# A change to a kernel

A Trainium2 kernel in raw Bass. Each change is traced through the code before it is run; then its result is given, and at the end why.

## The inputs

From the reference program:

~~~python
D_MODEL = 1024
BATCH = 1
SEQ = 256
DEPTH = 2
N_MIXERS = 2
N_RWKV_LAYERS = (DEPTH + 1) // 2
N_DSA_LAYERS = DEPTH // 2
N_META = 16
D_FF = 2816
NORM_EPS = 1e-6
HEAD_DIM = 64
ROPE_DIM = HEAD_DIM // 4
ROPE_THETA = 500000.0
RWKV_HEADS = D_MODEL // HEAD_DIM
D_DECAY_LORA = 64
D_AAA_LORA = 64
D_GATE_LORA = 160
RWKV_LN_EPS = 64e-5
ATT_HEADS = D_MODEL // HEAD_DIM
ATT_KV_HEADS = 4
ATT_GROUP = ATT_HEADS // ATT_KV_HEADS
IDX_HEADS = 8
IDX_DIM = 64
TOPK_MAX = 256
Q_BLOCK = 128
ATT_Q_W = ATT_HEADS * HEAD_DIM
ATT_KV_W = ATT_KV_HEADS * HEAD_DIM
IDX_Q_W = IDX_HEADS * IDX_DIM
ATT_SPLITS = (ATT_Q_W, ATT_Q_W + ATT_KV_W, ATT_Q_W + 2 * ATT_KV_W,
              ATT_Q_W + 2 * ATT_KV_W + IDX_Q_W, ATT_Q_W + 2 * ATT_KV_W + IDX_Q_W + IDX_DIM)
ATT_IN_W = ATT_Q_W + 2 * ATT_KV_W + IDX_Q_W + IDX_DIM + IDX_HEADS
DEPTH_2 = 1
RET_HEADS = 4
RET_DV = D_MODEL // RET_HEADS
RET_DK = RET_DV // 2
RET_CHUNK = 128
SC_WIDTH = D_MODEL
CONV_WIDTH = 3
NSA_DH = 64
WINDOW = 512
def setup_inputs(seed=0):
    out = dict(first_inputs(seed))
    for name, value in second_inputs(seed + 1).items():
        if name != "x":
            out[name + "_2"] = value
    return out
def setup_inputs(seed=0):
    import zlib
    import numpy as np
    out = dict(_drawn_inputs(seed))
    spreads = {}
    factors = {'rk_w1': 2.879,
     'rk_w2': 3.019,
     'rk_k_k': 2.696,
     'at_q_g': 8.0,
     'at_k_g': 8.0,
     'attn_norm_w_2': 3.171,
     'ret_norm_w_2': 39.097,
     'nsa_cmp_pos_2': 200.0,
     'ffn_norm_w_2': 15.925,
     'final_norm_w_2': 20.354,
     'nsa_cmp_w1_2': 3.472,
     'nsa_cmp_w2_2': 3.124}
    for name, (base, spread) in spreads.items():
        noise = np.random.default_rng([zlib.crc32(name.encode()), seed]).standard_normal(out[name].shape)
        drawn = base * np.exp(spread * noise) if base else spread * noise
        out[name] = __import__('jax').numpy.asarray(drawn.astype(out[name].dtype))
    for name, factor in factors.items():
        out[name] = (out[name] * factor).astype(out[name].dtype)
    return out
~~~

## The kernel

This version passes the check below. Parts that the changes do not touch are left out, as marked.

~~~python
from contextlib import ExitStack
import numpy as np
import concourse.bass as bass
from concourse import mybir
ALU = mybir.AluOpType
ACT = mybir.ActivationFunctionType
F32 = mybir.dt.float32
F32R = mybir.dt.float32r
AX_X = mybir.AxisListType.X
P = 128
D = 1024
DT = D // P
SEQ = 256
N_META = 16
T = SEQ + N_META
CHUNKS = [(0, N_META), (N_META, P), (N_META + P, P)]
HD = 64
FF = 2816
FT = FF // P
N_CMP = 15
RING = 4
PER = 16
HALF = PER // 2
SPLIT_RING = 4
# ... lines 25 to 50 left out
    for first, taken in (("rk_r", TIME_MIX), ("ret_in", MIXER)):
# ... lines 52 to 55 left out
PLAN = [STAGES[i] for i in ORDER]
# ... lines 57 to 64 left out
PLAN_STARTS, N_SLOTS = stage_starts()
# ... lines 66 to 71 left out
def source_slot(number):
    first = PLAN_STARTS[[name for name, _, _ in PLAN].index("at_in")]
# ... lines 74 to 81 left out
for _n, _c in (("norm", 48), ("mix", 48), ("w0", 8), ("a0", 8), ("k_k", 8), ("k_a", 8), ("r_k", 8),
               ("lnx_g", 8), ("lnx_b", 8), ("q_g", 1), ("k_g", 1), ("norm2", 8), ("ret_norm", 8),
               ("sc_conv", 24), ("cmp_pos", 32), ("ffn_norm2", 8), ("ffn_conv", 132), ("final", 8)):
    _param(_n, _c)
N_PARAM = sum(c for _, c in PARAMS.values())
# ... lines 87 to 99 stand in the diff
    r = np.arange(P)
    c["ident"][:] = np.eye(P)
    c["ones"][:] = 1
    c["head_ones"][:] = (r[:, None] // HD == r[None, :] // HD)
    for name, width, half in (("rope_swap", HD, 8), ("ret_swap", P, 64)):
        for base in range(0, P, width):
# ... lines 106 to 116 left out
    for t0, _ in CHUNKS:
        c["reset"][:, t0] = 0
    inv = (np.float32(500000.0) ** (-np.arange(0, 16, 2, dtype=np.float32) / 16)).astype(np.float32)
# ... lines 120 to 127 left out
    for n, (t0, size) in enumerate(CHUNKS):
        c["causal"][:, n] = np.arange(T)[None] <= t0 + r[:, None]
    c["neg"][:] = (c["causal"] - 1) * -NEG
    for n in range(2):
# ... lines 132 to 138 stand in the diff
def retention_decay():
    gamma = np.log1p(-(2.0 ** (-5.0 - np.arange(4))))
# ... lines 141 to 144 left out
def build(nc, stream, x_in, params, consts, decay, out):
    with ExitStack() as ctx:
# ... lines 147 to 150 left out
        S = Semaphores()
# ... lines 152 to 156 left out
        X = at_next("X", [P, DT, T])
        wring = at_next("wring", [P, RING, PER * P])
        par = at_next("par", [P, N_PARAM])
        con = at_next("con", [P, N_CONST])
        rms = at_next("rms", [P, 2, T])
# ... lines 162 to 166 left out
        group = at_next("group", [P, 9664])
        in_high = at_next("in_high", [P, DT, T], F32R)
        in_low = at_next("in_low", [P, DT, T], F32R)
        alone = place[0]
        AL = at_next("AL", [P, 80, T])
        H, T0, T1, T2, A = (AL[:, at:to, :] for at, to in ((0, 8), (8, 16), (16, 24), (24, 32), (32, 80)))
        place[0] = alone + DT * T * 4
        out_high = at_next("out_high", [P, DT, T], F32R)
# ... lines 175 to 178 left out
        normed = at_next("normed", [P, DT, T])
        silu_out = at_next("silu_out", [P, 2, T])
        hidden = at_next("hidden", [P, 2, T])
        conv_out = at_next("conv_out", [P, 2, 2, T])
        def at_unit(name, first, count, dtype=F32):
# ... lines 184 to 190 stand in the diff
        y_high, y_low = at_unit("y_high", 57, 8, F32R), at_unit("y_low", 65, 8, F32R)
        mix_high, mix_low = at_unit("mix_high", 0, 8, F32R), at_unit("mix_low", 8, 8, F32R)
        ps = ctx.enter_context(nc.psum_tensor("ps", [P, 8, 512], F32))
# ... lines 194 to 197 left out
        def param(name, n=0):
            at = PARAMS[name][0] + 8 * n
            return par[:, at:at + 8]
# ... lines 201 to 203 left out
        def eps(n):
            at = CONSTS["eps"][0] + n
            return con[:, at:at + 1]
        def carve(owner, *shapes):
            at, views = 0, []
            for shape in shapes:
                n = int(np.prod(shape))
                v = owner[:, at:at + n]
                if len(shape) == 2:
                    v = v.rearrange("p (a b) -> p a b", a=shape[0])
                if len(shape) == 3:
                    v = v.rearrange("p (a b c) -> p a b c", a=shape[0], b=shape[1])
                if len(shape) == 4:
                    v = v.rearrange("p (a b c d) -> p a b c d", a=shape[0], b=shape[1], c=shape[2])
                views.append(v)
                at += n
            assert at <= owner.shape[1], at
            return views
        ident, ones, head_ones = const("ident"), const("ones"), const("head_ones")
        rope_swap, ret_swap, level, tri = const("rope_swap"), const("ret_swap"), const("level"), const("tri")
# ... lines 224 to 226 left out
        DECAY = float(np.exp(-0.5))
# ... lines 228 to 247 left out
        rk_lora = rms
        (rk_head_rows,) = carve(group[:, 2 * SPLIT_RING * HALF * P:], (DT, 2, HD))
# ... lines 250 to 256 stand in the diff
        (ns_blk_k,) = carve(group[:, 2 * SPLIT_RING * HALF * P:], (16, 4 * N_CMP))
        (ns_blk_v,) = carve(U[:, 81:85, :].rearrange("p a t -> p (a t)"), (16, 4 * N_CMP))
# ... lines 259 to 271 stand in the diff
            for c in range(2):
                keys = (c + 1) * P
# ... lines 274 to 284 stand in the diff
        def beside(host, guest):
            due = next(guest, None)
            for done, _ in enumerate(host):
# ... lines 288 to 292 left out
        TB = slice(N_META, T)
# ... lines 294 to 305 left out
        BANK = []
        tiles_before, act_before, dve_before, owners = [], [], [], []
        n_act = n_dve = 2
        for name, kt, nt in PLAN:
# ... lines 310 to 312 left out
            for i in range(nt):
# ... lines 314 to 323 left out
                if by == "act":
                    n_act += 1
                    owners.append(("act_emptied", n_act))
                else:
                    n_dve += 1
# ... lines 329 to 334 stand in the diff
            return [i for i, s in enumerate(PLAN) if s[0] == name][nth]
        def tiles_done(name, nth=0):
            s = stage_number(name, nth)
            return tiles_before[s] + PLAN[s][2]
        def emptied(name, i):
            sem, value = owners[tiles_before[stage_number(name)] + i]
# ... lines 341 to 354 stand in the diff
                name = "slots_used" if n in WHOLE_SLOTS else "slots_split"
# ... lines 356 to 379 left out
        def _(pe):
# ... lines 381 to 474 left out
            def feed_forward(f, size=T, tokens=slice(0, T)):
                s = FFN_STAGES[f]
                base, a, d = tiles_before[s], act_before[s], dve_before[s]
                conv = PLAN[s][0] == "ffn2"
                for tile in range(base, base + 4):
                    if tile >= 4:
                        bank_free(tile)
                def pair(turn, p):
                    for half in range(2):
                        if conv:
                            value, step, name = d + 2 * (p - 2) + half + 1, 2 * RING, "dve_emptied"
                        elif half == 0:
                            value, step, name = a + p - 1, RING, "act_emptied"
                        else:
                            value, step, name = d + p - 1, RING, "dve_emptied"
                        pe.wait_ge(S[name], value if turn is None else turn * step + value)
                        there = None
                        if p == half == 0:
                            there = lambda k: pe.wait_ge(S["in_split"], DT * SPLIT_NORMS.index(FFN_NORMS[f]) + k + 1)
# ... lines 494 to 499 stand in the diff
                    pair(None, p)
                with pe.Fori(0, FT // RING) as turn:
                    for p in range(alone, alone + RING):
                        pair(turn, p)
                next_half[0] = half_at(PLAN_STARTS[s + 1])
                s += 1
                for i in range(DT):
                    tile = tiles_before[s] + i
                    bank_free(tile)
                    split_out_tile(BANK[tile], PLAN_STARTS[s] + i * FT, FT,
                                   lambda k: hid_high[:, k, tokens], lambda k: hid_low[:, k, tokens], None, size,
                                   (lambda k: pe.wait_ge(S["hidden_split"], FT * f + k + 1)) if i == 0 else None)
                    if i >= 2 and BEFORE_NORM.index(s) != 6:
                        norm_sum(BEFORE_NORM.index(s), i - 2, size)
# ... lines 514 to 518 left out
            def norm_sums(n, size=T, first=DT - 2):
                for k in range(first, DT):
                    norm_sum(n, k, size)
# ... lines 522 to 656 left out
            def rk_beside(g):
# ... lines 658 to 697 left out
                if g:
                    yield 26
                    rk_mean(before)
                    yield 30
# ... lines 702 to 711 stand in the diff
            linear("rk_w2", lambda k: rk_lora[:, 0, :])
            linear("rk_a1", lambda k: T1[:, k, :], before_k=lambda k: pe.wait_ge(S["rk_mixed_a"], k + 1))
# ... lines 714 to 761 left out
            gate = linear_by_two("rk_g2", lambda k: rk_lora[:, k, :])
# ... lines 763 to 771 left out
            next(gate)
            rk_variance(3)
            for _ in gate:
# ... lines 775 to 783 stand in the diff
                return split_tiles("at_in", lambda k: in_high[:, k, :], lambda k: in_low[:, k, :], T,
                                   lambda k: pe.wait_ge(S["in_split"], DT * SPLIT_NORMS.index(4) + k + 1))
# ... lines 786 to 871 left out
            def ds_turn(n, g, c, t0, keys, parts):
# ... lines 873 to 875 left out
                for kc, (k0, KC, _) in enumerate(parts):
                    for h in range(4):
                        mm = pe.transpose(ps[0:KC, 4 + kc, h * P:(h + 1) * P], at_p[:, n % 2, h, k0:k0 + KC], ident)
                mm.then_inc(S["ds_turned_probs"], 1)
            def ds_values(n, g, c, t0, keys, parts):
# ... lines 881 to 891 stand in the diff
            for m in range(len(DSA_STEPS) + 2):
# ... lines 893 to 896 left out
                if 1 <= m <= len(DSA_STEPS):
# ... lines 898 to 904 stand in the diff
                there = lambda k: pe.wait_ge(S["in_split"], DT * SPLIT_NORMS.index(6) + k + 1)
                return split_tiles(name, lambda k: in_high[:, k, TB], lambda k: in_low[:, k, TB], SEQ,
# ... lines 907 to 961 left out
            def nsa():
# ... lines 963 to 978 left out
                def values(n, g, c, *rest):
                    pe.wait_ge(S["ns_probs_copied"], n + 1)
                    if n > 2:
# ... lines 982 to 991 stand in the diff
                    yield nsa_tick(3 * m)
# ... lines 993 to 1043 left out
            norm_sums(8, SEQ)
        @block.scalar
# ... lines 1046 to 1051 stand in the diff
                    tile = tiles_before[s] + i
                    act.wait_ge(S["linear_ready"], tile + 1)
                    kw = {} if bias is None else {"bias": bias[:, i:i + 1]}
                    act.activation(put(i), ps[:, BANK[tile], 0:size], func(i), **kw).then_inc(S["act_emptied"], 1)
            squared = [0]
            def square(k):
                n, k = divmod(k, DT)
# ... lines 1059 to 1073 stand in the diff
            def high_part(half, turn=None):
                number, h = SPLIT_SLOTS[half // 2], half % 2
                slot, value = number % RING, 16 * (number // RING + 1)
                if h == 0:
                    act.wait_ge(S[f"slot{slot}_loaded"], value if turn is None else turn * 16 + value)
                if half >= SPLIT_RING:
                    value = half - SPLIT_RING + 2
                    act.wait_ge(S["halves_used"], value if turn is None else turn * 2 * RING + value)
                copy(w_high[:, half % SPLIT_RING, :], wring[:, slot, h * HALF * P:(h + 1) * HALF * P]
                     ).then_inc(S["w_high_ready"], 1)
            def high_parts(f, i, turn=None):
                for h in range(2):
                    high_part(half_at(PLAN_STARTS[FFN_STAGES[f]]) + 2 * i + h, turn)
# ... lines 1087 to 1093 left out
            def split_tiles(name, put=None, func=lambda i: ACT.Copy, size=T):
# ... lines 1095 to 1098 left out
                for i in range(PLAN[s][2]):
# ... lines 1100 to 1103 left out
                    if put and owners[tile][0] == "act_emptied":
                        act.wait_ge(S["linear_ready"], tile + 1)
                        act.activation(put(i), ps[:, BANK[tile], 0:size], func(i)).then_inc(S["act_emptied"], 1)
                    yield i
            def split_linear(name, put=None, func=lambda i: ACT.Copy, size=T):
                for _ in split_tiles(name, put, func, size):
                    pass
            def input_high(n, tokens, source):
                for k in range(DT):
                    act.wait_ge(S["normed_ready"], DT * SPLIT_NORMS.index(n) + k + 1)
                    copy(in_high[:, k, tokens], source[:, k, tokens]).then_inc(S["in_high_ready"], 1)
            def feed_forward(f, size=T, tokens=slice(0, T)):
# ... lines 1116 to 1123 stand in the diff
                    at = bass.ds(turn * RING + p, 1) if turn is not None else slice(p, p + 1)
                    copy(hid_high[:, at, TB], ps[:, 5 + p % 2:6 + p % 2, SEQ:2 * SEQ]
                         ).then_inc(S["hidden_high_ready"], 1)
                def pair(turn, p):
                    after = lambda value, step: value if turn is None else turn * step + value
                    if conv:
                        at = PARAMS["ffn_conv"][0]
                        for half in range(2):
# ... lines 1132 to 1135 left out
                            if half == 0 and (turn is not None or p >= 2):
                                act.wait_ge(S["hidden_ready"], after(p - 1, RING))
                            act.wait_ge(S["linear_ready"], after(base + 2 * p + half + 1, 2 * RING))
                            act.activation(conv_out[:, p % 2, half, TB], ps[:, (base + 2 * p + half) % 4, 0:SEQ],
                                           ACT.Copy, scale=tap).then_inc(S["conv_scaled"], 1)
                        if turn is not None or p >= 1:
                            hidden_high(turn, p - 1)
                        high_parts(f, p + 2, turn)
                        act.wait_ge(S["dve_emptied"], after(d + 2 * p + 1, 2 * RING))
# ... lines 1145 to 1151 stand in the diff
                        high_parts(f, p + 2, turn)
                alone = FT % RING
# ... lines 1154 to 1194 left out
            def rk_high(*tiles):
                for k in tiles:
# ... lines 1197 to 1205 stand in the diff
            linear("rk_w2", lambda i: A[:, 24 + i, :], lambda i: ACT.Sigmoid, param("w0"))
            def finished(name, i):
                tile = tiles_before[stage_number(name)] + i
                act.wait_ge(S["linear_ready"], tile + 1)
                return ps[:, BANK[tile], 0:T]
            def mixed_high(name, high, low, *tiles):
                for k in tiles:
                    act.wait_ge(S["rk_mixed_" + name], k + 1)
                    copy(high[:, k, :], low[:, k, :]).then_inc(S["rk_high"], 1)
# ... lines 1215 to 1289 left out
                    act.wait_ge(S["linear_ready"], tile + 1)
# ... lines 1291 to 1301 left out
            def dsa_index():
                yield 9
                act.wait_ge(S["ds_wi_turned"], 1)
                for n in range(2):
                    ins = copy(ds_wi[:, n, :], ps[:, 3, n * P:n * P + 8], 8 ** -0.5 * HD ** -0.5)
                ins.then_inc(S["ds_wi_copied"], 1)
# ... lines 1308 to 1315 left out
                act.activation(T2[:, 3, :], ps[:, 3, 0:T], ACT.Sqrt, bias=eps(EPS_RMS), scale=1.0 / HD
                               ).then_inc(S["ds_k_rooted"], 1)
# ... lines 1318 to 1324 stand in the diff
                yield 19
# ... lines 1326 to 1329 left out
            act.activation(ds_rms, ps[:, 3, 0:32].rearrange("p (n h) -> p n h", n=2), ACT.Sqrt, bias=eps(EPS_RMS),
                           scale=1.0 / HD).then_inc(S["ds_q_rooted"], 1)
            def ds_exponentials(n, g, c, t0, keys, parts):
                act.wait_ge(S["ds_max"], n + 1)
                for h in range(4):
                    row = at_p[:, n % 2, h, 0:keys]
                    ins = act.activation(row, row, ACT.Exp, bias=at_max[:, n % 2, h:h + 1],
                                         scale=ds_inv[:, c, 4 * g + h:4 * g + h + 1],
                                         accum_out=at_sum[:, n % 2, h:h + 1])
                ins.then_inc(S["ds_exp"], 1)
            def ds_copies(n, g, c, t0, keys, parts):
                act.wait_ge(S["ds_turned_probs"], n + 1)
                for kc, (k0, KC, _) in enumerate(parts):
                    ins = copy(at_pt[0:KC, kc, :, :], ps[0:KC, 4 + kc, :].rearrange("p (a t) -> p a t", a=4))
# ... lines 1344 to 1352 stand in the diff
                if m >= 2:
                    ds_o_copy(*DSA_STEPS[m - 2])
# ... lines 1355 to 1365 left out
            def retention():
# ... lines 1367 to 1380 left out
                for k in range(DT):
                    yield 44 + k
                    act.wait_ge(S["ret_y_ready"], k + 1)
                    copy(y_high[:, k, :], ret_o[:, k, :]).then_inc(S["ret_high"], 1)
            def mixer_inputs():
# ... lines 1386 to 1389 left out
                yield from split_tiles("nsa_in", unit, lambda i: ACT.Sigmoid if i == 28 else ACT.Copy, SEQ)
            beside(mixer_inputs(), retention())
# ... lines 1392 to 1398 stand in the diff
            begin("ret_mg")
# ... lines 1400 to 1407 stand in the diff
                    for q in range(4):
                        row = ns_p[:, n % 2, q, 0:keys.shape[1]]
                        ins = act.activation(row, row, ACT.Exp, bias=ns_max[:, n % 2, q:q + 1],
                                             accum_out=ns_sum[:, n % 2, q:q + 1])
                    ins.then_inc(S["ns_exp"], 1)
                def copies(n, g, c, branch, keys, bias, parts):
                    act.wait_ge(S["ns_turned_probs"], n + 1)
                    for kc, (k0, KC, _) in enumerate(parts):
                        ins = copy(ns_pt[branch][0:KC, kc, :, :], ps[0:KC, 5 + kc, :].rearrange("p (a t) -> p a t", a=4))
# ... lines 1417 to 1424 stand in the diff
                for m in range(count + 2):
# ... lines 1426 to 1434 left out
                act.wait_ge(S["linear_ready"], tiles_done("sc_out"))
# ... lines 1436 to 1438 left out
            def gate(name, i, before):
                act.wait_ge(*before)
                tile = tiles_before[stage_number(name)] + i
                act.wait_ge(S["linear_ready"], tile + 1)
                copy(gates[:, i, :], ps[:, BANK[tile], 0:SEQ]).then_inc(S["act_emptied"], 1)
# ... lines 1444 to 1508 left out
        def _(dve):
            def tt(o, a, b, op):
                return dve.tensor_tensor(o, a, b, op)
            def stt(o, a, scalar, b, op0, op1):
                return dve.scalar_tensor_tensor(out=o, in0=a, scalar=scalar, in1=b, op0=op0, op1=op1)
# ... lines 1514 to 1517 left out
            def norm(n, size, tokens, gain, done="h_ready"):
                dve.drain()
                dve.wait_ge(S["rms_ready"], n + 1)
                dve.reciprocal(rms[:, 1, 0:size], rms[:, 0, 0:size])
                dve.drain()
                if n not in SPLIT_NORMS:
                    for k in range(DT):
                        stt(H[:, k, tokens], X[:, k, tokens], gain[:, k:k + 1], rms[:, 1, 0:size], ALU.mult, ALU.mult
                            ).then_inc(S[done], 1)
                    return
                f = SPLIT_NORMS.index(n)
                source = normed if n in FFN_NORMS else T0
                for k in range(DT + 1):
                    if k < DT:
                        stt(source[:, k, tokens], X[:, k, tokens], gain[:, k:k + 1], rms[:, 1, 0:size],
                            ALU.mult, ALU.mult).then_inc(S["normed_ready"], 1)
                    if k:
                        dve.wait_ge(S["in_high_ready"], DT * f + k)
                        tt(in_low[:, k - 1, tokens], source[:, k - 1, tokens], in_high[:, k - 1, tokens].bitcast(F32),
                           ALU.subtract).then_inc(S["in_split"], 1)
            def split_hidden(turn, p, tokens):
                tile = bass.ds(turn * 2 + p, 1)
                dve.drain()
                dve.tensor_copy(hid_high[:, tile, tokens], hidden[:, p:p + 1, tokens])
# ... lines 1542 to 1555 stand in the diff
                at = PARAMS["ffn_conv"][0]
                def col(turn, i):
                    return slice(i, i + 1) if turn is None else bass.ds(turn * 2 + i, 1)
                def after(turn, value, step):
                    return value if turn is None else turn * step + value
                def pair(turn, p):
                    for half in range(2):
                        tap = lambda n: par[:, col(turn, at + 44 * n + 22 * half + p)]
                        u, dst = ps[:, (base + 2 * p + half) % 4, :], conv_out[:, p % 2, half, :]
                        dve.wait_ge(S["conv_scaled"], after(turn, 2 * p + half + 1, 4))
# ... lines 1566 to 1574 left out
                def low_part(turn, p):
                    dve.wait_ge(S["hidden_high_ready"], after(turn, p + 1, 2))
                    tt(hid_low[:, col(turn, p), TB], ps[:, 5 + p % 2:6 + p % 2, SEQ:2 * SEQ],
                       hid_high[:, col(turn, p), TB].bitcast(F32), ALU.subtract).then_inc(S["hidden_split"], 1)
# ... lines 1579 to 1583 left out
                with dve.Fori(0, FT // 2 - 1) as turn:
                    for p in range(2, 4):
                        pair(turn, p)
# ... lines 1587 to 1599 stand in the diff
                dve.reciprocal(rms[:, 1, :], rms[:, 0, :])
                for k in range(DT + 2):
# ... lines 1602 to 1617 left out
            R, K, V, W, B, G = (A[:, 8 * i:8 * i + 8, :] for i in range(6))
# ... lines 1619 to 1637 left out
                        dve.wait_ge(S["linear_ready"], tiles_before[stage_number("rk_a1")] + 1)
# ... lines 1639 to 1773 left out
                    dve.wait_ge(S["linear_ready"], tile + 1)
                    tt(A[:, 8 + k, :], ps[:, BANK[tile], 0:T], A[:, 8 + k, :], ALU.mult).then_inc(S["dve_emptied"], 1)
# ... lines 1776 to 1780 left out
            def rk_beside(g):
# ... lines 1782 to 1803 left out
                if g < 3:
                    for i in range(2):
                        yield 24 + 2 * i
                        rk_mask(after, 2, i)
                if g:
# ... lines 1809 to 1817 stand in the diff
            for i in range(2):
# ... lines 1819 to 1835 left out
            for _ in rk_finish(3):
# ... lines 1837 to 1848 stand in the diff
                dve.tensor_scalar(at_swap[:, i, :], rope_swap, column(gain), None, ALU.mult)
            def ds_select(n):
# ... lines 1851 to 1853 left out
                for h in range(8):
# ... lines 1855 to 1858 left out
                    if h == 0:
                        if n == 0:
                            dve.wait_ge(S["ds_wi_copied"], 1)
                        ins = dve.tensor_scalar(score, u, ds_wi[:, n, 0:1], None, ALU.mult)
                    else:
                        dve.drain()
                        ins = stt(score, u, ds_wi[:, n, h:h + 1], score, ALU.mult, ALU.add)
# ... lines 1866 to 1919 left out
            def ds_weighted(n, g, c, t0, keys, parts):
                inv, p = at_inv[:, n % 2, :], at_p[:, n % 2, :, 0:keys]
# ... lines 1922 to 1924 left out
                tt(p, p, inv.unsqueeze(2).to_broadcast([P, 4, keys]), ALU.mult).then_inc(S["ds_probs"], 1)
            def ds_low(n, g, c, t0, keys, parts):
                dve.wait_ge(S["ds_o_copied"], n + 1)
# ... lines 1928 to 1930 left out
            for m in range(len(DSA_STEPS) + 3):
                if m < len(DSA_STEPS):
                    ds_biased(*DSA_STEPS[m])
                if m >= 3:
# ... lines 1935 to 1943 stand in the diff
                return ps[:, first:first + 2, :].rearrange("p b (u t) -> p (b u) t", u=2)
# ... lines 1945 to 2027 left out
                dve.wait_ge(S["linear_ready"], tile + 1)
# ... lines 2029 to 2096 left out
    def twice(w):
        k, n = w.shape
        return np.repeat(w.reshape(k, n // HD, 1, HD), 2, axis=2).reshape(k, 2 * n)
# ... lines 2100 to 2103 left out
    cut = np.cumsum([0, 512, 512, 1024, 1024, 1024, 1024, 1024, 1024, 1536, 48, 3072])
    z = [z[:, a:b] for a, b in zip(cut[:-1], cut[1:])]
    kc, vc, ks, vs, kw, vw = np.split(z[8], 6, axis=1)
# ... lines 2107 to 2126 left out
    for start, (name, kt, nt), parts in zip(STARTS, STAGES, per_stage):
        assert sum(len(t) for t in parts) == kt * nt, name
# ... lines 2129 to 2165 left out
~~~

## The check

Each version is built for the chip and then run in the instruction-level simulator with its race detector on. The run must end, and the outputs must be finite and agree with the reference within bounds. A version can fail by a data race, a semaphore race, a deadlock, NaN or inf, wrong values, a read of memory that it has not written, or a refusal by the build. The simulator fills memory that was never written with NaN and refuses most reads of bytes that still belong to an earlier tile.

## Change 1, to the kernel above

~~~diff
--- before.py
+++ after.py
@@ -87,13 +87,14 @@
 CONSTS = {}
 def _const(name, *shape):
     CONSTS[name] = (sum(int(np.prod(s)) for _, s in CONSTS.values()), shape)
-for _n, _s in (("ident", (P,)), ("ones", (P,)), ("head_ones", (P,)), ("rope_swap", (P,)), ("ret_swap", (P,)),
+for _n, _s in (("ident", (P,)), ("ones", (P,)), ("eps", (4,)), ("head_ones", (P,)), ("rope_swap", (P,)), ("ret_swap", (P,)),
                ("level", (LEVELS, P)), ("level_0t", (P,)), ("tri", (2, P)), ("reset", (T,)), ("cos", (T,)), ("sin", (T,)),
                ("ret_cos", (SEQ,)), ("ret_sin", (SEQ,)), ("causal", (3, T)), ("neg", (3, T)),
-               ("neg_cmp", (2, N_CMP)), ("any_cmp", (2,)), ("eps", (3,)), ("pick", (224,)),
+               ("neg_cmp", (2, N_CMP)), ("any_cmp", (2,)), ("pick", (224,)),
                ("pick_head", (30,))):
     _const(_n, *_s)
 N_CONST = sum(int(np.prod(s)) for _, s in CONSTS.values())
+N_NORM_CONST = CONSTS["head_ones"][0]
 EPS_RMS, EPS_LNX, EPS_RET = range(3)
 def constants():
     c = {n: np.zeros((P,) + s, np.float32) for n, (_, s) in CONSTS.items()}
@@ -132,7 +133,7 @@
         t = n * P + r
         c["neg_cmp"][:, n] = np.where(np.arange(N_CMP) * 16 + 31 <= t[:, None], 0, NEG)
         c["any_cmp"][:, n] = t >= 31
-    c["eps"][:] = (1e-6, 64e-5, 1e-6)
+    c["eps"][:, :3] = (1e-6, 64e-5, 1e-6)
     c["pick"][:, 96:128] = 1
     c["pick_head"][r, 14 + r // HD] = 1
     return np.concatenate([c[n].reshape(P, -1) for n in CONSTS], axis=1)
@@ -184,7 +185,7 @@
             return nc.alloc_sbuf_tensor_at(name, [P, count, SEQ], dtype, offset=alone + first * SEQ * 4)
         U = at_unit("units", 0, 85)
         ns_q, ns_k, ns_v, ns_c = U[:, 0:8, :], U[:, 8:16, :], U[:, 16:20, :], U[:, 20:28, :]
-        gates, ns_g, ns_vtm = U[:, 20:28, :], U[:, 28, :], U[:, 29:33, :]
+        gates, ns_g = U[:, 20:28, :], U[:, 28, :]
         ret_qk, ret_o, ret_g = U[:, 33:41, :], U[:, 41:49, :], U[:, 49:57, :]
         ret_square, ret_tmp, ret_decay, merged = U[:, 57:65, :], U[:, 65:73, :], U[:, 73:81, :], U[:, 73:81, :]
         sc_b, sc_c = U[:, 41:49, :], U[:, 49:57, :]
@@ -250,7 +251,7 @@
         at_flat = A[:, :, :].rearrange("p a t -> p (a t)")
         at_p = H[:, :, :].rearrange("p (n h) t -> p n h t", n=2)
         at_pt = at_flat[:, 20 * T:20 * T + 1536].rearrange("p (c h t) -> p c h t", c=3, h=4)
-        at_vtm = at_flat[:, 40 * T:40 * T + 768].rearrange("p (c v) -> p c v", c=3)
+        at_vtm = at_flat[:, 40 * T:40 * T + 1536].rearrange("p (c g a v) -> p c g a v", c=3, g=4, a=2)
         at_swap, at_bias = T2[:, 5, 0:256].rearrange("p (a b) -> p a b", a=2), T2[:, 6:8, :]
         (ds_wi, ds_top, ds_rms, ds_inv, at_max, at_sum, at_inv) = carve(
             small, (2, 8), (8,), (2, 16), (2, 16), (2, 4), (2, 4), (2, 4))
@@ -259,13 +260,17 @@
         (ns_gate, ns_hid_k, ns_hid_v, ns_cmp_k, ns_cmp_v, ns_max, ns_sum, ns_inv) = carve(
             small, (2, 48), (2, 4 * N_CMP), (2, 4 * N_CMP), (4 * N_CMP,), (4, HD), (2, 4), (2, 4), (2, 4))
         (ns_p,) = carve(U[:, 33:41, :].rearrange("p a t -> p (a t)"), (2, 4, SEQ))
-        ns_pt = (carve(group[:, 2 * SPLIT_RING * HALF * P + 64 * N_CMP:], (1, 4, P))[0],
+        ns_pt = (carve(rms[:, :, :].rearrange("p a t -> p (a t)"), (1, 4, P))[0],
                  carve(U[:, 81:85, :].rearrange("p a t -> p (a t)"), (2, 4, P))[0],
                  carve(U[:, 16:20, :].rearrange("p a t -> p (a t)"), (2, 4, P))[0])
+        ns_vtm = (carve(U[:, 29:33, :].rearrange("p a t -> p (a t)"), (2, 4, 2, HD))[0],
+                  carve(group[:, 2 * SPLIT_RING * HALF * P:], (2, 4, 2, HD))[0])
+        ns_cmp_twice = [v.rearrange("p (g a v) -> p g a v", g=2, a=2)
+                        for v in (ns_cmp_v.rearrange("p a v -> p (a v)"), ns_g)]
         ret_vt = ret_square.rearrange("p a t -> p (a t)").rearrange("p (c j v) -> p c j v", c=2, j=8)
         ret_st = ret_tmp.rearrange("p (h c) q -> p h c q", h=4)
         DSA_STEPS = [(4 * n + g, g, n, CHUNKS[n + 1][0], CHUNKS[n + 1][0] + P,
-                      [(k0, KC, at_vtm[0:KC, kc, g * HD:(g + 1) * HD]) for kc, (k0, KC) in enumerate(CHUNKS[:n + 2])])
+                      [(k0, KC, at_vtm[0:KC, kc, g, :, :].rearrange("p a v -> p (a v)")) for kc, (k0, KC) in enumerate(CHUNKS[:n + 2])])
                      for n in range(2) for g in range(4)]
         NSA_STEPS = []
         for g in range(4):
@@ -274,11 +279,11 @@
                 for branch in (1, 2, 0):
                     if branch:
                         k, bias = ns_k[:, 4 * branch - 4 + g, 0:keys], const("neg")[:, 1 + c, N_META:N_META + keys]
-                        parts = [(kc * P, P, ns_vtm[:, 2 * kc + branch - 1, g * HD:(g + 1) * HD])
+                        parts = [(kc * P, P, ns_vtm[kc][:, branch - 1, g, :, :].rearrange("p a v -> p (a v)"))
                                  for kc in range(c + 1)]
                     else:
                         k, bias = ns_cmp_k[:, g * N_CMP:(g + 1) * N_CMP], const("neg_cmp")[:, c, :]
-                        parts = [(0, N_CMP, ns_cmp_v[0:N_CMP, g, :])]
+                        parts = [(0, N_CMP, ns_cmp_twice[g // 2][0:N_CMP, g % 2, :, :].rearrange("p a v -> p (a v)"))]
                     NSA_STEPS.append((len(NSA_STEPS), g, c, branch, k, bias, parts))
         def nsa_tick(t):
             return 1 + t * 59 // 77
@@ -329,6 +334,7 @@
                     owners.append(("dve_emptied", n_dve))
         FFN_STAGES = [i for i, st in enumerate(PLAN) if st[0] in ("ffn", "ffn2")]
         FFN_NORMS = (0, 2, 3, 5, 7)
+        LATE = (0, 2, 3, 5)
         SPLIT_NORMS = (0, 2, 3, 4, 5, 6, 7)
         BEFORE_NORM = [None] + [i for i, st in enumerate(PLAN) if st[0] in ("ffn_out", "rk_o", "at_o", "mix_out")]
         def stage_number(name, nth=0):
@@ -341,14 +347,17 @@
             return S[sem], value
         @block.sync
         def _(sp):
-            sp.dma_start(con[:, :], consts).then_inc(S["consts_loaded"], 16)
-            sp.dma_start(par[:, :], params).then_inc(S["consts_loaded"], 16)
-            sp.dma_start(X[:, :, :], x_in).then_inc(S["x_loaded"], 16)
             loaded = [S[f"slot{i}_loaded"] for i in range(RING)]
             def load(slot, number):
                 sp.dma_start(wring[:, slot, :], stream[source_slot(number)]).then_inc(loaded[slot], 16)
-            for n in range(RING):
-                load(n, n)
+            load(0, 0)
+            sp.dma_start(par[:, :], params).then_inc(S["params_loaded"], 16)
+            sp.dma_start(X[:, :, :], x_in).then_inc(S["x_loaded"], 16)
+            sp.dma_start(con[:, 0:N_NORM_CONST], consts[:, 0:N_NORM_CONST]).then_inc(S["norm_consts_loaded"], 16)
+            load(1, 1)
+            load(2, 2)
+            sp.dma_start(con[:, N_NORM_CONST:], consts[:, N_NORM_CONST:]).then_inc(S["consts_loaded"], 16)
+            load(3, 3)
             runs = []
             counts = {"slots_split": 0, "slots_used": 0}
             for n in range(N_SLOTS - RING):
@@ -494,6 +503,10 @@
                         split_out_tile((base + 2 * p + half) % 4, PLAN_STARTS[s] + (2 * p + half) * DT, DT,
                                        lambda k: in_high[:, k, tokens], lambda k: in_low[:, k, tokens],
                                        turn, size, there)
+                        if p == half == 0 and FFN_NORMS[f] in LATE:
+                            if f == 0:
+                                pe.wait_ge(S["norm_consts_loaded"], 16)
+                            norm_sums(FFN_NORMS[f], size, 0 if f == 0 else DT - 2)
                 assert half_pending[0]
                 alone = FT % RING
                 for p in range(alone):
@@ -702,10 +715,9 @@
                     rk_variance(before)
             pe.sem_inc(S["act_emptied"], 2)
             pe.sem_inc(S["dve_emptied"], 2)
-            pe.wait_ge(S["consts_loaded"], 32)
             full = slice(0, T)
-            norm_sums(0, first=0)
             feed_forward(0)
+            pe.wait_ge(S["consts_loaded"], 16)
             norm_sums(1)
             linear("rk_w1", lambda k: T0[:, k, :], before_k=lambda k: pe.wait_ge(S["rk_mixed_w"], k + 1))
             pe.wait_ge(*emptied("rk_w1", 0))
@@ -775,9 +787,7 @@
                 pass
             split_linear("rk_o", lambda k: y_split[0][:, k, :], lambda k: y_split[1][:, k, :], T,
                          lambda k: pe.wait_ge(S["rk_y_split"], k + 1))
-            norm_sums(2)
             feed_forward(1)
-            norm_sums(3)
             feed_forward(2)
             norm_sums(4)
             def dsa_inputs():
@@ -881,11 +891,9 @@
                 pe.wait_ge(S["ds_probs_copied"], n + 1)
                 if n:
                     pe.wait_ge(S["ds_o_copied"], n)
-                for h in range(4):
-                    p, u = HD * (h % 2), h // 2
-                    for kc, (k0, KC, v) in enumerate(parts):
-                        mm = pe.matmul(ps[p:p + HD, 7, u * P:(u + 1) * P], v, at_pt[0:KC, kc, h, :],
-                                       start=(kc == 0), stop=(kc == len(parts) - 1))
+                for kc, (k0, KC, v) in enumerate(parts):
+                    mm = pe.matmul(ps[:, 7, :], v, at_pt[0:KC, kc, :, :].rearrange("p h t -> p (h t)"),
+                                   start=(kc == 0), stop=(kc == len(parts) - 1))
                 mm.then_inc(S["ds_o_ready"], 1)
             pe.wait_ge(S["ds_q_ready"], 1)
             pe.wait_ge(S["ds_q_rooted"], 1)
@@ -898,7 +906,6 @@
                     ds_turn(*DSA_STEPS[m - 1])
             split_linear("at_o", lambda k: out_high[:, k, TB], lambda k: out_low[:, k, TB], SEQ,
                          lambda k: pe.wait_ge(S["ds_split"], 5 + k // 2))
-            norm_sums(5, SEQ)
             feed_forward(3, SEQ, TB)
             norm_sums(6, SEQ, 0)
             def inputs(name):
@@ -982,10 +989,9 @@
                         pe.wait_ge(S["ns_o_copied"], 2 * g + c)
                     of_keys = [(v, ns_pt[step[3]][0:KC, kc]) for step in NSA_STEPS[n - 2:n + 1]
                                for kc, (k0, KC, v) in enumerate(step[6])]
-                    for q, par, u, p in rk_heads:
-                        for i, (v, pt) in enumerate(of_keys):
-                            mm = pe.matmul(ps[p:p + HD, 7, u * P:(u + 1) * P], v, pt[:, q, :],
-                                           start=(i == 0), stop=(i == len(of_keys) - 1))
+                    for i, (v, pt) in enumerate(of_keys):
+                        mm = pe.matmul(ps[:, 7, :], v, pt.rearrange("p q t -> p (q t)"),
+                                       start=(i == 0), stop=(i == len(of_keys) - 1))
                     mm.then_inc(S["ns_o_ready"], 1)
                 count = len(NSA_STEPS)
                 for m in range(count + 2):
@@ -1046,6 +1052,8 @@
         def _(act):
             def copy(o, i, scale=1.0):
                 return act.activation(o, i, ACT.Copy, scale=scale)
+            def twice(v, rows):
+                return v.rearrange("p (g v) -> p g v", g=4).unsqueeze(2).to_broadcast([rows, 4, 2, HD])
             def linear(name, put, func=lambda i: ACT.Copy, bias=None, nth=0, size=T):
                 s = stage_number(name, nth)
                 for i in range(PLAN[s][2]):
@@ -1059,15 +1067,23 @@
                 if n:
                     act.wait_ge(S["dve_emptied"], dve_before[BEFORE_NORM[n]] + k + 1)
                 tokens = TB if n >= 5 else slice(0, T)
+                if n in LATE:
+                    act.activation(in_high[:, k, tokens], X[:, k, tokens], ACT.Copy, scale=param("norm", n)[:, k:k + 1]
+                                   ).then_inc(S["in_high_ready"], 1)
                 act.activation(normed[:, k, tokens], X[:, k, tokens], ACT.Square).then_inc(S["squares_ready"], 1)
                 squared[0] += 1
             def norm(n, size, tokens):
                 if n in FFN_NORMS:
                     high_parts(FFN_NORMS.index(n), 0)
                 if n == 0:
+                    act.wait_ge(S["params_loaded"], 16)
                     act.wait_ge(S["x_loaded"], 16)
                 for k in range(squared[0], DT * n + DT):
                     square(k)
+                if n in LATE:
+                    high_parts(FFN_NORMS.index(n), 1)
+                if n == 0:
+                    act.wait_ge(S["norm_consts_loaded"], 16)
                 act.wait_ge(S["square_sum_ready"], n + 1)
                 act.activation(rms[:, 0, 0:size], ps[:, 4, 0:size], ACT.Sqrt, bias=eps(EPS_RMS), scale=1.0 / D
                                ).then_inc(S["rms_ready"], 1)
@@ -1116,8 +1132,9 @@
                 s = FFN_STAGES[f]
                 base, a, d = tiles_before[s], act_before[s], dve_before[s]
                 conv = PLAN[s][0] == "ffn2"
-                input_high(FFN_NORMS[f], tokens, normed)
-                high_parts(f, 1)
+                if conv:
+                    input_high(FFN_NORMS[f], tokens, normed)
+                    high_parts(f, 1)
                 def hidden_high(turn, p):
                     tile = FT * f + p + 1
                     act.wait_ge(S["hidden_ready"], p + 1 if turn is None else turn * RING + (p + 1))
@@ -1145,7 +1162,7 @@
                         act.activation(ps[:, 5 + p % 2, 0:SEQ], conv_out[:, p % 2, 0, TB], ACT.Silu
                                        ).then_inc(S["silu_ready"], 1)
                     else:
-                        act.wait_ge(S["linear_ready"], after(base + 2 * p + 1, 2 * RING))
+                        act.wait_ge(S["gate_scaled"], after(FT * f + p + 1, RING))
                         act.wait_ge(S["dve_emptied"], after(d + p - 1, RING))
                         act.activation(silu_out[:, p % 2, tokens], ps[:, (base + 2 * p) % 4, 0:size], ACT.Silu
                                        ).then_inc(S["act_emptied"], 1)
@@ -1197,9 +1214,9 @@
                     act.wait_ge(*emptied("rk_g2", k))
                     copy(y_split[0][:, k, :], A[:, 8 + k, :]).then_inc(S["rk_y_high"], 1)
             full = slice(0, T)
-            act.wait_ge(S["consts_loaded"], 32)
             norm(0, T, full)
             feed_forward(0)
+            act.wait_ge(S["consts_loaded"], 16)
             begin("rk_k")
             norm(1, T, full)
             linear("rk_w1", lambda i: rk_lora[:, 0, :], lambda i: ACT.Tanh)
@@ -1318,7 +1335,7 @@
                 for c, (t0, C) in enumerate(CHUNKS):
                     yield 15 + c
                     act.wait_ge(S["ds_v_turned"], c + 1)
-                    copy(at_vtm[0:C, c, :], ps[0:C, 3, 0:256]).then_inc(S["ds_v_copied"], 1)
+                    copy(at_vtm[0:C, c, :, :, :], twice(ps[0:C, 3, 0:256], C)).then_inc(S["ds_v_copied"], 1)
                 yield 18
                 relu(1, 0)
                 relu(1, 1)
@@ -1344,9 +1361,12 @@
                 ins.then_inc(S["ds_probs_copied"], 1)
             def ds_o_copy(n, g, c, t0, keys, parts):
                 act.wait_ge(S["ds_o_ready"], n + 1)
-                o = ps[:, 7, 0:256].rearrange("p (u t) -> p u t", u=2)
-                copy(A[:, 2 * g:2 * g + 2, t0:t0 + P], o)
-                copy(out_high[:, 2 * g:2 * g + 2, t0:t0 + P], o).then_inc(S["ds_o_copied"], 1)
+                for half in range(2):
+                    p = slice(HD * half, HD * half + HD)
+                    o = ps[p, 7, :].rearrange("p (u r t) -> p r u t", u=2, r=2)[:, half, :, :]
+                    copy(A[p, 2 * g:2 * g + 2, t0:t0 + P], o)
+                    ins = copy(out_high[p, 2 * g:2 * g + 2, t0:t0 + P], o)
+                ins.then_inc(S["ds_o_copied"], 1)
             for m in range(len(DSA_STEPS) + 2):
                 if m < len(DSA_STEPS):
                     ds_exponentials(*DSA_STEPS[m])
@@ -1392,7 +1412,8 @@
             linear("cmp_k1", lambda i: ns_hid_k[:, i, :], lambda i: ACT.Gelu_apprx_tanh, size=4 * N_CMP)
             act.wait_ge(S["ns_turned"], 1)
             for c in range(2):
-                copy(ns_vtm[:, 2 * c:2 * c + 2, :], ps[:, 3 + c, :].rearrange("p (a v) -> p a v", a=2))
+                for a in range(2):
+                    copy(ns_vtm[c][:, a, :, :, :], twice(ps[:, 3 + c, a * 256:(a + 1) * 256], P))
                 ins = copy(ns_gate[:, c, :], ps[:, 5, c * P:c * P + 48])
             ins.then_inc(S["ns_turned_copied"], 1)
             linear("cmp_v1", lambda i: ns_hid_v[:, i, :], lambda i: ACT.Gelu_apprx_tanh, size=4 * N_CMP)
@@ -1400,8 +1421,10 @@
             linear("cmp_k2", lambda i: ns_cmp_k[:, :], size=4 * N_CMP)
             tile = tiles_before[stage_number("cmp_v2")]
             act.wait_ge(S["linear_ready"], tile + 1)
-            copy(ns_cmp_v[0:N_CMP, :, :], ps[0:N_CMP, BANK[tile], 0:256].rearrange("p (a v) -> p a v", a=4)
-                 ).then_inc(S["act_emptied"], 1)
+            values = twice(ps[0:N_CMP, BANK[tile], 0:256], N_CMP)
+            for n in range(2):
+                ins = copy(ns_cmp_twice[n][0:N_CMP, :, :, :], values[:, 2 * n:2 * n + 2, :, :])
+            ins.then_inc(S["act_emptied"], 1)
             def nsa():
                 def exponentials(n, g, c, branch, keys, *rest):
                     act.wait_ge(S["ns_max"], n + 1)
@@ -1417,8 +1440,11 @@
                     ins.then_inc(S["ns_probs_copied"], 1)
                 def o_copy(n, g, c, *rest):
                     act.wait_ge(S["ns_o_ready"], 2 * g + c + 1)
-                    copy(ns_q[:, 2 * g:2 * g + 2, c * P:(c + 1) * P], ps[:, 7, 0:256].rearrange("p (u t) -> p u t", u=2)
-                         ).then_inc(S["ns_o_copied"], 1)
+                    for half in range(2):
+                        p = slice(HD * half, HD * half + HD)
+                        ins = copy(ns_q[p, 2 * g:2 * g + 2, c * P:(c + 1) * P],
+                                   ps[p, 7, half * 256:(half + 1) * 256].rearrange("p (u t) -> p u t", u=2))
+                    ins.then_inc(S["ns_o_copied"], 1)
                 def rounded(k):
                     copy(y_high[:, k, :], ns_q[:, k, :]).then_inc(S["ns_high"], 1)
                 count = len(NSA_STEPS)
@@ -1542,14 +1568,27 @@
                 dve.drain()
                 tt(hid_low[:, tile, tokens], hidden[:, p:p + 1, tokens], hid_high[:, tile, tokens].bitcast(F32),
                    ALU.subtract).then_inc(S["hidden_split"], 1)
-            def feed_forward(s, size=T, tokens=slice(0, T)):
-                base, a = tiles_before[s], act_before[s]
+            def rest(n, k, tokens):
+                dve.wait_ge(S["in_high_ready"], DT * SPLIT_NORMS.index(n) + k + 1)
+                stt(in_low[:, k, tokens], X[:, k, tokens], param("norm", n)[:, k:k + 1],
+                    in_high[:, k, tokens].bitcast(F32), ALU.mult, ALU.subtract).then_inc(S["in_split"], 1)
+            def feed_forward(f, size=T, tokens=slice(0, T)):
+                s = FFN_STAGES[f]
+                base, a, inv = tiles_before[s], act_before[s], rms[:, 1, 0:size]
+                assert base % 4 == 0
+                dve.wait_ge(S["rms_ready"], FFN_NORMS[f] + 1)
+                dve.reciprocal(inv, rms[:, 0, 0:size])
+                dve.drain()
                 with dve.Fori(0, FT // 2) as turn:
                     for p in range(2):
+                        gate, up = ps[:, 2 * p, 0:size], ps[:, 2 * p + 1, 0:size]
+                        dve.wait_ge(S["linear_ready"], turn * 4 + (base + 2 * p + 1))
+                        tt(gate, gate, inv, ALU.mult).then_inc(S["gate_scaled"], 1)
                         dve.wait_ge(S["linear_ready"], turn * 4 + (base + 2 * p + 2))
+                        tt(up, up, inv, ALU.mult)
+                        dve.drain()
                         dve.wait_ge(S["act_emptied"], turn * 2 + (a + p + 1))
-                        tt(hidden[:, p, tokens], ps[:, (base + 2 * p + 1) % 4, 0:size], silu_out[:, p, tokens],
-                           ALU.mult).then_inc(S["dve_emptied"], 1)
+                        tt(hidden[:, p, tokens], up, silu_out[:, p, tokens], ALU.mult).then_inc(S["dve_emptied"], 1)
                         split_hidden(turn, p, tokens)
             def conv_feed_forward(s):
                 base = tiles_before[s]
@@ -1587,13 +1626,17 @@
                         low_part(turn, p - 1)
                         product(turn, p)
                 low_part(None, FT - 1)
-            def residual(name, nth=0, size=T, tokens=slice(0, T), factor=1.0):
+            def residual(name, nth=0, size=T, tokens=slice(0, T), factor=1.0, then=None):
                 s = stage_number(name, nth)
                 for i in range(DT):
                     tile = tiles_before[s] + i
                     dve.wait_ge(S["linear_ready"], tile + 1)
                     stt(X[:, i, tokens], ps[:, BANK[tile], 0:size], factor, X[:, i, tokens], ALU.mult, ALU.add
                         ).then_inc(S["dve_emptied"], 1)
+                    if then is not None and i:
+                        rest(then, i - 1, tokens)
+                if then is not None:
+                    rest(then, DT - 1, tokens)
             def rk_norm():
                 dve.drain()
                 dve.wait_ge(S["rms_ready"], 2)
@@ -1809,9 +1852,12 @@
                     yield 27
                     rk_center(before)
             full = slice(0, T)
-            dve.wait_ge(S["consts_loaded"], 32)
-            norm(0, T, full, param("norm", 0))
+            dve.wait_ge(S["params_loaded"], 16)
+            dve.wait_ge(S["x_loaded"], 16)
+            for k in range(DT):
+                rest(0, k, full)
             feed_forward(0)
+            dve.wait_ge(S["consts_loaded"], 16)
             residual("ffn_out", 0, factor=0.5)
             rk_norm()
             rk_inputs()
@@ -1837,12 +1883,10 @@
                 pass
             rk_gate(6, 7)
             rk_low(6, 7)
-            residual("rk_o")
-            norm(2, T, full, param("norm", 2))
-            feed_forward(stage_number("ffn", 1))
-            residual("ffn_out", 1, factor=0.5)
-            norm(3, T, full, param("norm", 3))
-            feed_forward(stage_number("ffn", 2))
+            residual("rk_o", then=2)
+            feed_forward(1)
+            residual("ffn_out", 1, factor=0.5, then=3)
+            feed_forward(2)
             residual("ffn_out", 2, factor=0.5)
             norm(4, T, full, param("norm", 4))
             for i, gain in enumerate(("q_g", "k_g")):
@@ -1935,9 +1979,8 @@
                     ds_low(*DSA_STEPS[m - 3])
                 if 1 <= m <= len(DSA_STEPS):
                     ds_weighted(*DSA_STEPS[m - 1])
-            residual("at_o", size=SEQ, tokens=TB)
-            norm(5, SEQ, TB, param("norm", 5))
-            feed_forward(stage_number("ffn", 3), SEQ, TB)
+            residual("at_o", size=SEQ, tokens=TB, then=5)
+            feed_forward(3, SEQ, TB)
             residual("ffn_out", 3, SEQ, TB, 0.5)
             norm(6, SEQ, TB, param("norm2"))
             def heads(first):
~~~

### Trace

1. Hunks in order.
- Constants: `eps` becomes (4,) and moves to third place. `N_NORM_CONST` is the offset of `head_ones`, 128+128+4 = 260. `c["eps"][:, :3]` is filled.
- Views: `ns_vtm` is split between U[29:33] and `group[8192:]`. `at_vtm` grows from 768 to 1536 floats. `ns_pt[0]` moves onto `rms`. `ns_cmp_twice` takes `ns_cmp_v` and `ns_g`.
- Sync: three DMAs are reordered and the constants split in two. New semaphores are `params_loaded` and `norm_consts_loaded`; `consts_loaded` now ends at 16.
- PE: norm sums for 0, 2, 3, 5 move behind the first FFN tile. DSA and NSA value products become one 128x512 matmul per key part, in bank 7.
- ACT: `in_high` is written in `square` for `LATE` norms. SiLU waits on `gate_scaled`. Value copies are doubled, and output copies are split by half.
- DVE: `rest` writes `in_low`, and the FFN multiplies gate and up by `inv` in PSUM.

2. Are the constants present before each early read? `ones` occupies columns 128..255 and `eps` 256..259, all in the first DMA. PE waits `norm_consts_loaded` 16 before `norm_sums(0, first 0)`, and ACT waits for it before `eps(EPS_RMS)`. ACT waits `params_loaded` and `x_loaded` before the squares, and DVE waits for both before `rest(0, k)`. Each semaphore has exactly one DMA, so 16 means that DMA landed. The rest of `con` is waited for by PE, ACT and DVE after `feed_forward(0)`. No printed line still asks for 32. Column 3 of `eps` is zero from `np.zeros`.

3. Split counts. `in_high_ready` for norm 2 starts at 8*index(2) = 8. ACT square(16) waits `dve_emptied` for residual tile 0, writes `in_high[:,0]`, then squares. DVE does residual tile 1, then `rest(2, 0)` waits 9. Does ACT need anything from DVE past that point? Only tile k for square k, so there is no cycle. The last trip is residual 7, rest 6, rest 7 waiting 16. Norm 4 then uses 25..32, and norm 5 uses 33..40 over `TB`. `rest` reads an X tile that DVE wrote itself; ACT's wait on `dve_emptied` and DVE's wait on ACT order that read through semaphores.

4. Are `in_high` and `in_low` free that early? For norm 3 the earlier readers are the FFN input products, and residual tile 0 follows an `ffn_out` tile issued after them. MATMULs complete in program order per the Trainium skill's TensorE page, so that closes. For norm 5 the reader was `at_in`, earlier still. For norm 2 the concurrent reader is `rk_o`, through `y_split`, whose definition is left out. If it named `in_high`, the early write would race; no printed line says so. This remains an exposure.

5. Can the moved norm sums deadlock? PE tile 0 of an FFN waits for `in_split` up to k=7, which needs only squares' `in_high` copies and `rest`. Then `norm_sums` waits for squares 6 and 7. ACT issues all squares before `high_parts(f, 1)`, so a wait there for `halves_used` cannot withhold them. For halves h0+2 and h0+3 the values are h0 and h0+1. Even if h0+1 needs tile 0 used, and its signal is deferred into tile 1, PE reaches tile 1 without `rms_ready`: banks 0..3 are checked on entry against the preceding stage's emptying. At f=0 halves 0..3 skip that wait. ACT then waits for `square_sum_ready` n+1, which PE supplies. Bank 4 is separate from the FFN's 0..3.

6. FFN loops. ACT's p=0 waits `gate_scaled` 22f+1, and p=1 waits 22f+2. The dynamic trips p=2..5 wait turn*4+22f+p+1, ending at turn 4, p=5: 22f+22. DVE makes one increment per pair, 22 per FFN. DVE's gate wait is turn*4+base+2p+1, and the last, turn 10, p 1, is base+43, the gate tile of pair 21. `assert base % 4 == 0` makes banks 2p and 2p+1 right; ACT's (base+2p)%4 gives the same gate bank.
The order is PE gate tile, DVE scale, ACT SiLU, `act_emptied`, PE reuse. For up it is scale, `drain`, product, `dve_emptied`. The semaphores therefore keep engines apart on each bank, as the Trainium skill's PSUM page requires. Each multiply by `inv` has one PSUM input and one SBUF input, and a 4-byte PSUM output. Gate p+1 lies in another bank than SiLU p.

7. `inv` lives in `rms[:,1]`. ACT rewrites only `rms[:,0]` at the next norm, after the FFN's output tiles. The reciprocal is followed by a `drain`. At norm 2 `rms` was `rk_lora`; PE's `rk_g2` reads precede `square_sum_ready`. Scaling per token commutes with the product over channels, so the algebra holds.

8. DSA values. The weights are [KC,128], `v` twice, and the moving operand has 4*128 = 512 columns: exactly one fp32 bank. The single group's start covers its own bank. Head h sits at columns 128h in both partition halves. `(u r t)` with r = half picks heads 0,2 for the lower half and 1,3 for the upper, matching the removed `p, u = HD*(h%2), h//2`. The final `then_inc` comes last on ACT. `at_vtm` now reaches A units 40 to 45.65; printed neighbours end at 25.65 (`at_pt`). Other A users are partly unseen. The copy shape is [C,4,2,64] on both sides.

9. NSA values. The output copy takes columns half*256 for partitions 64*half, so q = 2*par+u is needed. The removed loop `for q, par, u, p in rk_heads` names par and u but its table is left out. The four-way order with par outer fits, yet is not printed. Columns 256..511 of bank 7 are newly written; no printed user of them appears beside NSA.

10. Moved NSA memory. `ns_vtm[1]` is 1024 floats at 8192, ending at 9216 of 9664, and overlays `ns_blk_k` (960). ACT writes it after `linear("cmp_k1")` has waited for every such tile, so PE has finished reading the block. `ns_vtm[0]` fills U[29:33], 1024 floats. `ns_cmp_twice[1]` is 256 floats over `ns_g`; its gate transpose preceded `ns_turned`, which ACT has waited for. Rows 0..14 are written in both halves before `act_emptied`. `ns_pt[0]` needs 512 of 544 floats of `rms`; norm 6 has been consumed, and at norm 7 `rms[:,0]` is ACT's own later write, after the `ns_o_ready` waits, and DVE's reciprocal into `rms[:,1]` waits for `rms_ready` after it. Copying `keys` rows 0:15 covers what the product reads.

11. Weighing. No printed line yields a wrong count, unwritten read or cycle. The remaining exposures are `y_split`, the order in `rk_heads`, and A units 43..45. The riskiest new access is ACT's early `in_high` write inside `square`, closed for norms 3 and 5 by `act.wait_ge(S["dve_emptied"], dve_before[BEFORE_NORM[n]] + k + 1)`, and for norm 2 only if `y_split` lies elsewhere. If a fault exists, a data race there would be met first. The forecast is a pass.

Verdict before the run: it passes the check (chance of passing: 71 in 100).

### Result

The version deadlocked.

~~~text
DeadlockException: Deadlock detected!
simulate(): machine quiescent with 61 timeline(s) still parked — deadlock:
  core 0 I-13804: parked on SemWait { wait: SyncWait { sync_type: semaphore, id: 228, ant_name: Some("normed_ready"), wait_mode: sem_ge_imm, wait_value: Some(25), wait_reg: None }, receive_overhead_ns: 8 }
  core 0 I-15639: parked on SemWait { wait: SyncWait { sync_type: semaphore, id: 213, ant_name: Some("w_high_ready"), wait_mode: sem_ge_reg, wait_value: None, wait_reg: Some("Pool_tmp_15636") }, receive_overhead_ns: 35 }
  core 0 I-16809: parked on SemWait { wait: SyncWait { sync_type: semaphore, id: 214, ant_name: Some("in_high_ready"), wait_mode: sem_ge_imm, wait_value: Some(25), wait_reg: None }, receive_overhead_ns: 7 }
[cut]
~~~

## Trying a fix

In the printed part of the cut message one wait is for `normed_ready` 25 and another for `in_high_ready` 25. For norm 4, `SPLIT_NORMS.index(4)` is 3, so `input_high` waits for 8*3+1 = 25 at k=0, while DVE's `norm` waits for 24+1 = 25 `in_high_ready` before its first `in_low`. The change replaced DVE's `norm` for norms 0, 2, 3 and 5 by `rest`, which increments `in_split` but never `normed_ready`. By then norm 4 has supplied only counts 1 and 2, and each side waits for the other. The repair has to number `normed_ready` over norms 4, 6 and 7 only. The one wait in `input_high` serves all three, with first values 1, 9 and 17; `in_high_ready` and `in_split` still count all seven norms.

~~~diff
--- before.py
+++ after.py
@@ -1127,5 +1127,6 @@
             def input_high(n, tokens, source):
                 for k in range(DT):
-                    act.wait_ge(S["normed_ready"], DT * SPLIT_NORMS.index(n) + k + 1)
+                    early = [m for m in SPLIT_NORMS if m not in LATE]
+                    act.wait_ge(S["normed_ready"], DT * early.index(n) + k + 1)
                     copy(in_high[:, k, tokens], source[:, k, tokens]).then_inc(S["in_high_ready"], 1)
             def feed_forward(f, size=T, tokens=slice(0, T)):
~~~

DVE gives eight `normed_ready` increments in each of norms 4, 6 and 7, so the waits 1..8, 9..16 and 17..24 each match their tile, and `in_high_ready` reaches 25. No memory is added. The risks are a left-out line that also waits on `normed_ready` by the old numbering, and a fault in the doubled DSA or NSA values, or in the head order of `rk_heads`, which the deadlock hid. A pass remains the likelier result. Chance of passing: 80 in 100.

The patched version passed the check.

The run confirms the new numbering of `normed_ready`, and none of the risks in the forecast showed; the patched version was not run on a chip. The callers of `input_high` for norms 4 and 6 are left out, so their starts at 1 and 9 rest on that wait and on the run's end. The patch cures the fault. The try's words "has to number" are too strict: by the same count, one `normed_ready` increment in each call of `rest` would keep the old base of every norm; that was not run. The patch gives up no overlap and no part of the change, and no printed line shows another wait to mend.

## Why change 1 failed

The deciding rule is semaphore arithmetic from the code: an absolute wait is met only if the increments that can happen without that wait having passed, summed over all users of the semaphore, reach its value. Before the change all seven split norms passed through DVE's `norm`, eight increments each, so a norm's place in `SPLIT_NORMS` gave the right base. Even all eight increments of norm 4 would have stayed short of its wait. The `w_high_ready` wait, by register, is likely a consequence. A chip would hang too (not run); the Trainium skill's page "Debugging Trainium Hangs" lists unsatisfiable semaphore waits as a cause.

The trace in hindsight. Step 3 recounted `in_high_ready` ("Norm 4 then uses 25..32"), which is right because `square` now increments it for the late norms, but it did not count `normed_ready`. No step did: step 1 also failed to list that the DVE calls `norm(0, T, full, param("norm", 0))`, `norm(2, ...)`, `norm(3, ...)` and `norm(5, ...)` were removed. The likely assumption was that a norm left on the old path kept its old base.

Printed code showed otherwise: `.then_inc(S["normed_ready"], 1)` stands only in DVE's `norm`, while `act.wait_ge(S["normed_ready"], DT * SPLIT_NORMS.index(n) + k + 1)` is unchanged. The comparison was available before the run.

Step 11's "No printed line yields a wrong count" is false, and its choice of a data race as the likeliest fault was misplaced. Its exposures, `y_split`, `rk_heads` and the upper A units, raised no failure in the patched version.

To carry over. When some users of a cumulative semaphore move to another path, recount its increments and every remaining absolute wait, including waits in functions that the diff does not touch.
